# A change to a kernel

A Trainium2 kernel in Tile. Each change is traced through the code before it is run; then its result is given, and at the end why.

## The inputs

From the reference program:

~~~python
D_MODEL = 1024
BATCH = 1
SEQ = 2048
DEPTH = 1
CHUNK = 64
MEM_LEN = 256
FOX_HEADS = 8
FOX_HEAD_DIM = 64
FOX_WIDTH = FOX_HEADS * FOX_HEAD_DIM
POOL_WIDTH = D_MODEL - FOX_WIDTH
POOL_WINDOWS = (2, 4, 8, 16)
POOL_GROUPS = len(POOL_WINDOWS)
POOL_GROUP_DIM = POOL_WIDTH // POOL_GROUPS
IN_COLS = 3 * FOX_WIDTH + POOL_WIDTH + FOX_HEADS
MEM_HEADS = 4
MEM_HEAD_DIM = 128
MEM_WIDTH = MEM_HEADS * MEM_HEAD_DIM
D_FF = ((-(-8 * D_MODEL // 3) + 255) // 256) * 256
Q_BLOCK = 128
EPS = 1e-6
kernel_name = "fox_pool_hybrid_encoder"
_drawn_inputs = setup_inputs
def setup_inputs(seed: int = 0) -> dict:
    key = jax.random.key(seed)
    ks = jax.random.split(key, 24)
    f32 = jnp.float32
    D = D_MODEL
    def nrm(k, shape, fan_in):
        return jax.random.normal(k, shape, f32) * (fan_in ** -0.5)
    def gain(k, shape):
        return 1.0 + 0.05 * jax.random.normal(k, shape, f32)
    return {
        "x": jax.random.normal(ks[0], (BATCH, SEQ, D), f32),
        "mem": jax.random.normal(ks[1], (BATCH, MEM_LEN, D), f32),
        "g_mix": gain(ks[2], (DEPTH, D)),
        "w_in": nrm(ks[3], (DEPTH, D, IN_COLS), D),
        "b_forget": 3.0 + 0.5 * jax.random.normal(ks[4], (DEPTH, FOX_HEADS), f32),
        "g_q_fox": gain(ks[5], (DEPTH, FOX_HEAD_DIM)),
        "g_k_fox": gain(ks[6], (DEPTH, FOX_HEAD_DIM)),
        "w_pool": nrm(ks[7], (DEPTH, POOL_GROUPS, POOL_GROUP_DIM, POOL_GROUP_DIM), POOL_GROUP_DIM),
        "pool_scale": gain(ks[8], (DEPTH, POOL_WIDTH)),
        "w_out": nrm(ks[9], (DEPTH, D, D), D),
        "g_mem_q": gain(ks[10], (DEPTH, D)),
        "g_mem_kv": gain(ks[11], (DEPTH, D)),
        "w_mem_q": nrm(ks[12], (DEPTH, D, MEM_WIDTH), D),
        "w_mem_kv": nrm(ks[13], (DEPTH, D, 2 * MEM_WIDTH), D),
        "g_q_mem": gain(ks[14], (DEPTH, MEM_HEAD_DIM)),
        "g_k_mem": gain(ks[15], (DEPTH, MEM_HEAD_DIM)),
        "w_mem_out": nrm(ks[16], (DEPTH, MEM_WIDTH, D), MEM_WIDTH),
        "g_ffn": gain(ks[17], (DEPTH, D)),
        "w_gate_up": nrm(ks[18], (DEPTH, D, 2 * D_FF), D),
        "w_down": nrm(ks[19], (DEPTH, D_FF, D), D_FF),
    }
def setup_inputs(seed=0):
    import zlib
    import numpy as np
    out = dict(_drawn_inputs(seed))
    spreads = {}
    factors = {'g_q_fox': 6.075,
     'g_k_fox': 5.966,
     'g_mem_q': 8.0,
     'g_mem_kv': 8.0,
     'g_q_mem': 8.0,
     'g_k_mem': 8.0,
     'g_ffn': 8.0}
    for name, (base, spread) in spreads.items():
        noise = np.random.default_rng([zlib.crc32(name.encode()), seed]).standard_normal(out[name].shape)
        drawn = base * np.exp(spread * noise) if base else spread * noise
        out[name] = __import__('jax').numpy.asarray(drawn.astype(out[name].dtype))
    for name, factor in factors.items():
        out[name] = (out[name] * factor).astype(out[name].dtype)
    return out
~~~

## The kernel

This version passes the check below. Parts that the changes do not touch are left out, as marked.

~~~python
from contextlib import ExitStack
import concourse.bass as bass
import concourse.tile as tile
from concourse import mybir
from concourse.masks import make_identity
from concourse._compat import with_exitstack
F32 = mybir.dt.float32
F32R = mybir.dt.float32r
AF = mybir.ActivationFunctionType
ALU = mybir.AluOpType
AX = mybir.AxisListType
PSUM = bass.MemoryType.PSUM
DRAM = bass.MemoryType.DRAM
P = 128
S = 2048
D = 1024
KD = D // P
NT = S // P
# ... lines 19 to 25 left out
MW = MH * P
FF = 2816
NF = FF // P
# ... lines 29 to 33 left out
def block_kernel(ctx: ExitStack, tc: tile.TileContext, x, xT, memT, cols, rows, w_qkvf, w_p, w_pool, w_out,
                 w_mem_q, w_mem_kv, w_mem_out, w_gu, w_down, g_ffn_row, out):
    nc = tc.nc
    EN = mybir.EngineType
    in_order = lambda *more: tc.manual_schedule(engines={EN.PE, *more})
    act, dve, pool, pe, sp = nc.scalar, nc.vector, nc.gpsimd, nc.tensor, nc.sync
    def opened(stack, name, bufs=1, **kw):
# ... lines 41 to 43 left out
    def sub_hi(lo, src, hi, eng=None):
        (eng or dve).tensor_tensor(out=lo, in0=src, in1=f(hi), op=ALU.subtract)
    def mm3(ps, st, mv, first, last, goes_on=False):
        (sh, sl), (mh, ml) = st, mv
        pe.matmul(ps, lhsT=sh, rhs=mh, start=first, stop=False, skip_group_check=goes_on)
        pe.matmul(ps, lhsT=sh, rhs=ml, start=False, stop=False, skip_group_check=goes_on)
        pe.matmul(ps, lhsT=sl, rhs=mh, start=False, stop=last, skip_group_check=goes_on)
# ... lines 51 to 58 left out
    dr = opened(ctx, "dr", space=DRAM)
# ... lines 60 to 91 left out
    h2d = [dr.tile([P, D], F32, name=f"h2d{n}") for n in range(NT)]
    xTk = xT.rearrange("(k p) t -> p k t", p=P)
    B = 256
# ... lines 95 to 102 left out
    class Slots:
# ... lines 104 to 106 left out
        def take(self, dt):
            n = self.free.pop(0)
            return n, self.pl.tile(self.shape, dt, tag=f"{self.name}{n}", name=f"{self.name}{n}", bufs=1)
    xsl = Slots(xp, [P, 2, B], "xl", 9)
    xlow = []
    def x_load(b, src=xTk, qs=range(4)):
        while len(xlow) > 4:
            xsl.free.append(xlow.pop(0))
        tiles = []
# ... lines 116 to 120 left out
    def x_split(tiles, part=None, qs=range(4)):
        for q in qs:
# ... lines 123 to 130 left out
            m, lo = xsl.take(F32R)
# ... lines 132 to 137 left out
    def x_parts(tiles):
        return tuple(zip(*(x_part(tiles, k) for k in range(KD))))
    def split_gain(hi, lo, raw, gain):
        act.activation(hi, raw, AF.Copy, scale=gain)
        dve.scalar_tensor_tensor(out=lo, in0=raw, scalar=gain, in1=f(hi), op0=ALU.mult, op1=ALU.subtract)
    def split(hi, lo, raw, gain=None, eng=None):
        if gain is None:
            act.copy(hi, raw)
            sub_hi(lo, raw, hi, eng)
        else:
            split_gain(hi, lo, raw, gain)
# ... lines 149 to 153 left out
    with ExitStack() as c0:
# ... lines 155 to 157 left out
        def token_sums(part):
            ssp = tpp.tile([P, 2], F32, tag="ss", name="ss", bufs=1)
            for j in range(2):
                for c in range(2):
                    pe.matmul(ssp[:, j:j + 1], lhsT=part[:, c, j * P:(j + 1) * P], rhs=ones[:, 0:1], start=c == 0,
# ... lines 163 to 170 left out
        first = in_order(EN.DVE, EN.Activation, EN.Pool, EN.SP)
        first.__enter__()
# ... lines 173 to 178 left out
        def load_kv(k):
            wk[k] = w_in_hi(k, F32)[:, :2 * MW]
            sp.dma_start(wk[k], w_mem_kv[k * P:(k + 1) * P, :])
        def split_kv(k):
            t_ = slab(k % 3, dt=F32R)
            hi, lo = t_[:, :2 * MW], t_[:, 2 * MW:]
            split(hi, lo, wk[k], g_mem_kv[:, k:k + 1])
            return hi, lo
        def load_w_in(k):
            n, raw = wsl.take(F32) if k < KD - 1 else (None, slab(3))
            w_raw[k] = n, raw[:, :QKVF]
            sp.dma_start(w_raw[k][1], w_qkvf[k * P:(k + 1) * P, :])
        def split_w_in(k):
            n, raw = w_raw[k]
            whi[k] = w_in_hi(k, F32R)
            wlo[k] = wsl.take(F32R)[1]
            split(whi[k][:], wlo[k][:], raw, g_mix[:, k:k + 1])
            wsl.free.append(n)
# ... lines 197 to 201 left out
        mpart = xp.tile([P, 2, B], F32, tag="part", name="part", bufs=1)
        mr = cst.tile([P, 2], F32, name="mr")
        for k in range(KD):
# ... lines 205 to 210 left out
            for m in range(2):
                ms_ = slice(m * P, (m + 1) * P)
                for a in range(2):
                    as_ = slice(a * MW, (a + 1) * MW)
                    mm3(kv[m][a][:], (mh[:, ms_], ml[:, ms_]), (wh[:, as_], wl[:, as_]), k == 0, k == KD - 1)
# ... lines 216 to 224 left out
            if k == 5:
                part = xp.tile([P, 2, B], F32, tag="part", name="part", bufs=1)
                x_split(xt, part[:])
# ... lines 228 to 232 left out
        mks, msk = ([zp.tile([P, MH, P], F32, tag="st", name="mks", bufs=4) for _ in range(2)] for _ in range(2))
# ... lines 234 to 236 left out
        for n in range(2, 4):
            sp.dma_start(mkvd[n], f(mkv[n]))
        kvs.close()
        def mem_key_norms():
            for m in range(2):
                act.activation(msk[m][:], mks[m][:], AF.Square)
                ms = zp.tile([P, MH], F32, tag="mkms", name="mkms", bufs=2)
                dve.tensor_reduce(out=ms[:], in_=msk[m][:], axis=AX.X, op=ALU.add)
# ... lines 245 to 248 left out
        def mem_keys():
            for m in range(2):
# ... lines 251 to 253 left out
                ms_ = slice(m * P, (m + 1) * P)
                split_gain(mkh[:, :, ms_], mkl[:, :, ms_], tp[:], gk_mem)
            for n in range(2):
                sp.dma_start(mkvd[n], f(mkv[n]))
        with ExitStack() as c1:
            zpp = opened(xstack, "zpp", space=PSUM)
            def project(i, j, hs, ls, ns, k_outer=False):
                zps = {n: zpp.tile([P, ZB], F32, tag="z", name="zps", bufs=4) for n in ns}
                ts = slice(j * P, (j + 1) * P)
                for k, n in ([(k, n) for k in range(KD) for n in ns] if k_outer else [(k, n) for n in ns for k in range(KD)]):
                    sl = slice(n * ZB, (n + 1) * ZB)
                    mm3(zps[n][:], (hs[k][:, ts], ls[k][:, ts]), (whi[k][:, sl], wlo[k][:, sl]), k == 0, k == KD - 1)
# ... lines 266 to 271 left out
            ssp = token_sums(part)
# ... lines 273 to 277 left out
            def normed_heads(i, z):
# ... lines 279 to 283 left out
                sp.dma_start(vd[:, :, i, :].rearrange("h p c -> p h c"), vq[:, :1024].rearrange("p (h c) -> p h c", h=H))
                dve.tensor_tensor(out=fl[:, :, i], in0=z[:, 1536:1544], in1=bfor, op=ALU.add)
# ... lines 286 to 289 left out
                dve.tensor_reduce(out=ms[:], in_=qf, axis=AX.X, op=ALU.add)
# ... lines 291 to 304 left out
            def to_heads(i, zr, qs):
                for q in qs:
# ... lines 307 to 312 left out
                    sp.dma_start(qkT[q][:, :, i * P:(i + 1) * P].rearrange("h p t -> p h t"), st[:])
            wp = opened(lstack, "wp")
            def project_p(hs, ls, zs, ks):
                per = NG // len(zs)
                for k, g in ([(k, g) for k in ks for g in range(NG)] if per == 1 else
                             [(k, g) for g in range(NG) for k in ks]):
                    mm3(zs[g // per][:, g % per], (wph[k][:, g * P:(g + 1) * P], wpl[k][:, g * P:(g + 1) * P]),
                        (hs[k], ls[k]), k == 0, k == KD - 1)
            def load_w_p(pl, k):
# ... lines 322 to 324 left out
                sp.dma_start(w_raw[k], w_p[k * P:(k + 1) * P, :])
            def split_w_p(k):
                split(wph[k][:], wpl[k][:], w_raw[k], g_mix[:, k:k + 1])
# ... lines 328 to 330 left out
            for b in range(NB):
                hs, ls = x_parts(xt)
                for j in range(2):
# ... lines 334 to 340 left out
                    else:
# ... lines 342 to 346 left out
                        if j == 0:
                            ssp = token_sums(part)
                        zps.update(project(i, j, hs, ls, range(1, 4)))
# ... lines 350 to 356 left out
                    if j == 0:
                        if b + 1 < NB:
                            part = xp.tile([P, 2, B], F32, tag="part", name="part", bufs=1)
                            x_split(xt, part[:])
# ... lines 361 to 365 left out
            zs = [zpp.tile([P, 2, B], F32, tag="z", name="zp", bufs=4) for _ in range(NG)]
            to_heads(NT - 2, zr, (3,))
# ... lines 368 to 377 left out
            to_heads(NT - 1, zr, range(4))
            first.__exit__(None, None, None)
    cdr = cd[:].rearrange("(h i) t -> h (i t)", h=H)
    def load_values(h):
        v = hp.tile([P, NT, P], F32R, tag="v", name="v", bufs=2)
        sp.dma_start(f(v[:]), vd[h])
        return v
    def load_head(h, pl, queue=sp):
# ... lines 386 to 393 left out
    with xstack:
        wq_ = opened(xstack, "wo_pool", side="right")
        pt = opened(xstack, "pt", side="right")
        def load_split(pl, src, name, eng=None):
            hi = pl.tile([P, 512], F32R, name=name + "h")
            lo = pl.tile([P, 512], F32R, name=name + "l")
            raw = zp.tile([P, 4, P], F32, tag="st", name="wr", bufs=4)
            sp.dma_start(raw[:] if len(src.shape) == 3 else raw[:].rearrange("p a c -> p (a c)"), src)
            split(hi[:], lo[:], raw[:].rearrange("p a c -> p (a c)"), eng=eng)
            return hi, lo
# ... lines 404 to 415 left out
        def windows(b, zs, rb, prev):
            pT = pt.tile([P, NG, HIS + B], F32, tag="pT", name="pT", bufs=2)
            if prev is None:
                pool.memset(pT[:, :, :HIS], 0.0)
            else:
                dve.tensor_copy(pT[:, :, :HIS], prev[:, :, B:B + HIS])
            per = NG // len(zs)
            for i, z in enumerate(zs):
# ... lines 424 to 427 left out
            for st in range(NG):
# ... lines 429 to 431 left out
                dve.tensor_tensor(out=nx[:, st:, lead:], in0=cur[:, st:, lead:],
                                   in1=cur[:, st:, lead - sh:HIS + B - sh], op=ALU.add)
                dve.scalar_tensor_tensor(out=mixed[:, st], in0=nx[:, st, HIS:], scalar=1.0 / (2 * sh),
                                         in1=pT[:, st, HIS:], op0=ALU.mult, op1=ALU.subtract)
                if b == 0:
                    dve.tensor_tensor(out=mixed[:, st, :HIS], in0=nx[:, st, HIS:2 * HIS], in1=pinv[:, st],
                                      op=ALU.mult)
                    dve.tensor_tensor(out=mixed[:, st, :HIS], in0=mixed[:, st, :HIS], in1=pT[:, st, HIS:2 * HIS],
                                      op=ALU.subtract)
# ... lines 441 to 446 left out
        def pooled(mxh, mxl):
            poh = pt.tile([P, NG, B], F32R, tag="poh", name="poh")
            pol = pt.tile([P, NG, B], F32R, tag="pol", name="pol")
            for i in range(2):
                op = zpp.tile([P, 2, B], F32, tag="z", name="op", bufs=4)
                for j in range(2):
                    g = 2 * i + j
                    mm3(op[:, j], (wph2[:, g], wpl2[:, g]), (mxh[:, g], mxl[:, g]), True, True)
# ... lines 455 to 458 left out
        def out_pool(b, poh, pol):
            for j in range(2):
                i = 2 * b + j
                ts = slice(j * P, (j + 1) * P)
                xr = pt.tile([P, D], F32, tag="xr", name="xr", bufs=4)
                sp.dma_start(xr[:], x[i * P:(i + 1) * P, :])
                for a in range(2):
                    ps = tpp.tile([P, 512], F32, tag="tp", name="oo", bufs=3)
                    for g in range(NG):
                        mm3(ps[:], (poh[:, g, ts], pol[:, g, ts]), (wop[g, a][0][:], wop[g, a][1][:]),
                            g == 0, g == NG - 1)
                    as_ = slice(a * 512, (a + 1) * 512)
                    dve.tensor_tensor(out=xr[:, as_], in0=ps[:], in1=xr[:, as_], op=ALU.add)
                pool.dma_start(h1d[i][:], xr[:])
        def cumulated():
            HN = H * NT
# ... lines 475 to 480 left out
            dve.scalar_tensor_tensor(out=e[:], in0=mn[:], scalar=2.0, in1=flv, op0=ALU.mult, op1=ALU.subtract)
            act.activation(e[:], e[:], AF.Exp)
            act.activation(e[:], e[:], AF.Ln, bias=ones[:, 0:1], scale=1.0)
            dve.tensor_tensor(out=e[:], in0=mn[:], in1=e[:], op=ALU.subtract)
            tots = pt.tile([P, H, NT], F32, name="tots")
            car = pt.tile([P, H, NT], F32, name="car")
# ... lines 487 to 490 left out
            for i in range(1, NT):
                pool.tensor_tensor(out=car[:, :, i:i + 1], in0=car[:, :, i - 1:i], in1=tots[:, :, i - 1:i], op=ALU.add)
            yield
            loc = tpp.tile([P, HN], F32, tag="ss", name="loc", bufs=1)
            pe.matmul(loc[:], lhsT=utri[:], rhs=e[:], start=True, stop=True)
            dve.tensor_tensor(out=e[:], in0=loc[:], in1=car[:].rearrange("p h i -> p (h i)"), op=ALU.add)
            yield
# ... lines 498 to 500 left out
            sp.dma_start(cd[:], mn[:])
            yield
        with in_order():
            prev, mxs, pos, cum = None, {}, {}, cumulated()
            for n in range(NB + 2):
                if n < NB:
# ... lines 507 to 509 left out
                    else:
                        zs = [zpp.tile([P, 2, B], F32, tag="z", name="zp", bufs=4) for _ in range(2)]
# ... lines 512 to 523 left out
                    if 1 <= n <= 3:
                        next(cum)
                    prev, *mxs[n] = windows(n, zs, rb, prev)
                if n == 5:
                    head0 = load_head(0, hpa)
                if n == NB:
                    lstack.close()
                    hp = opened(hps, "hp")
                    v0 = load_values(0)
                if n - 2 >= 0:
                    out_pool(n - 2, *pos.pop(n - 2))
                if 0 <= n - 1 < NB:
                    pos[n - 1] = pooled(*mxs.pop(n - 1))
# ... lines 537 to 545 left out
    def load_cat(i):
        c = hp.tile([P, NT, P], F32R, tag="v", name="v", bufs=2)
        cats[i] = c[:, :NG], c[:, NG:2 * NG], f(c[:, 2 * NG:3 * NG])
        sp.dma_start(cats[i][2], catT[i // 4][:, i % 4 * P:(i % 4 + 1) * P].rearrange("(k p) t -> p k t", p=P))
    def split_cat(i):
        hi, lo, raw = cats[i]
        dve.tensor_copy(hi, raw)
        sub_hi(lo, raw, hi)
    with ExitStack() as c0:
# ... lines 555 to 560 left out
        def later(n, fn):
            due.append([n, fn])
# ... lines 563 to 568 left out
        def score_items(unit):
# ... lines 570 to 574 left out
            for q in range(4):
# ... lines 576 to 578 left out
                unit["rows"].append(s)
                cm = hp.tile([P, 512], F32, tag="cm", name="cm", bufs=3)
                w_ = (q + 1) * P
                pool.affine_select(out=cm[:, :w_], in_=cb[:, 512 * b:512 * b + w_], pattern=[[-1, w_]],
                                   compare_op=ALU.is_ge, fill=BIG, base=q * P, channel_multiplier=1)
                mx = tpool.tile([P, 5], F32, tag="mx", name="mx", bufs=8)
                for c in range(b + 1):
                    w = min(512, n - 512 * c)
                    wn = max(256, w)
                    cs = slice(512 * c, 512 * c + w)
                    ps = sps.tile([P, 512], F32, tag="s", name="sps", bufs=3)
                    for a, kk in enumerate((kh, kl)):
                        pe.matmul(ps[:, :wn], lhsT=qs[:, i * P:(i + 1) * P], rhs=kk[:, 512 * c:512 * c + wn],
                                  start=(a == 0), stop=(a == 1))
                    dve.tensor_tensor_reduce(out=s[:, cs], in0=ps[:, :w], in1=(cm[:, :w] if c == b else cb[:, cs]),
                                             scale=1.0, scalar=BIG, op0=ALU.add, op1=ALU.min, accum_out=mx[:, c:c + 1])
                    if c == b:
                        ng = mx[:, 4:5] if b else mx[:, 0:1]
                        if b:
                            later(3, lambda mx=mx, ng=ng: dve.tensor_reduce(out=ng, in_=mx[:, :b + 1], axis=AX.X,
                                                                             op=ALU.min))
                        def expo(s=s, l=l, q=q, ng=ng, n=n, g=0):
                            w2 = min(1024, n - 1024 * g)
                            sl = slice(1024 * g, 1024 * g + w2)
# ... lines 603 to 606 left out
                    yield True
            later(EX + X2 + INV, lambda: inverse(unit))
        def inverse(unit):
# ... lines 610 to 612 left out
            pool.tensor_tensor(out=li[:], in0=l[:, :, 0], in1=l[:, :, 1], op=ALU.add)
            dve.reciprocal(li[:], li[:])
            sp.dma_start(ld[4 * h + b].rearrange("q t -> t q"), li[:])
            later(BACK, lambda: inverse_back(unit))
        def inverse_back(unit):
            h, b = unit["u"]
            unit["lb"] = lbs = tpool.tile([DH, 512], F32, tag="lbs", name="lbs", bufs=3)
            sp.dma_start(lbs[:], ld[4 * h + b].rearrange("q t -> (q t)").partition_broadcast(DH))
        def finish(unit, acc):
# ... lines 622 to 624 left out
            dve.tensor_tensor(out=fo[:], in0=acc[:DH, :], in1=fo[:], op=ALU.add)
# ... lines 626 to 631 left out
        def value_items(unit):
# ... lines 633 to 637 left out
            state = dict(n=0)
# ... lines 639 to 643 left out
            def step(flush=False):
# ... lines 645 to 649 left out
            for j in range(nk):
# ... lines 651 to 660 left out
                sl = slice(q0 * P, 512)
# ... lines 662 to 672 left out
                wait.append([lag, (j, qa, ph, pl)])
                step()
                yield True
            def drain():
                step(True)
# ... lines 678 to 680 left out
        units = [dict(u=(h, b)) for h in range(H) for b in range(NT // 4)]
# ... lines 682 to 685 left out
        def load_w_of():
            parts = halves(hpa)
            for n, (hi, lo) in enumerate(parts):
                wof[n // 2, n % 2] = hi, lo
                def load(n=n, hi=hi, lo=lo):
                    g, a = n // 2, n % 2
                    raw = spool.tile([P, 512], F32, tag="s0", name="wofr", bufs=4)
                    sp.dma_start(raw[:], w_out[g * P:(g + 1) * P, a * 512:(a + 1) * 512])
                    later(14, lambda: split(hi, lo, raw[:], eng=pool))
                later(4 + 4 * n, load)
        def load_w_q():
            parts = halves(hpb)
            for c in range(4):
                raw = spool.tile([P, 1024], F32, tag="s1", name="wqr", bufs=4)
                sp.dma_start(raw[:].rearrange("p (k c) -> p k c", k=2),
                             w_mem_q[c * 2 * P:(c + 1) * 2 * P, :].rearrange("(k p) c -> p k c", p=P))
                for n in range(2 * c, 2 * c + 2):
                    wq[n] = hi, lo = parts[n]
                    job = lambda hi=hi, lo=lo, n=n, v=raw[:, n % 2 * 512:(n % 2 + 1) * 512]: \
                          split(hi, lo, v, g_mem_q[:, n:n + 1])
                    if n < 2:
                        later(8 + 2 * n, job)
                    else:
                        rest.append(job)
        def all_scores():
            for un in units:
# ... lines 712 to 717 left out
                yield from score_items(un)
# ... lines 719 to 721 left out
        def all_values():
            for un in units:
                yield from value_items(un)
        with in_order(EN.DVE, EN.Activation):
            sg, vg = all_scores(), all_values()
            lead, more = 0, True
            while True:
                if more and lead < LEAD:
                    n = next(sg, None)
                    more = n is not None
                    lead += more
                else:
                    n = next(vg, None)
                    if n is None:
                        break
                    lead -= 1
                tick()
            while due:
                tick()
    def turn(bank, src, n, hi, lo, gain=None):
        for q in range(0, n, 4):
            tp = bank()
            for e_ in range(4):
                pe.transpose(tp[:, e_], src[:, q + e_], ident[:])
            if gain is None:
                act.copy(hi(q), tp[:])
                sub_hi(lo(q), tp[:], hi(q))
            else:
                act.activation(hi(q), tp[:], AF.Copy, scale=gain)
                dve.scalar_tensor_tensor(out=lo(q), in0=tp[:], scalar=gain, in1=f(hi(q)), op0=ALU.mult,
                                         op1=ALU.subtract)
    FT = 512
# ... lines 754 to 759 stand in the diff
        n = SLABS.index(op)
        hi, lo = (slab(2 * (n % 2) + c, (hpa, hpb)[n // 2], F32R) for c in range(2))
        ops[op] = [(hi[:, j * FT:(j + 1) * FT], lo[:, j * FT:(j + 1) * FT]) for j in range(4)]
    def token_ops(ps_, j, raw, sums, names, eng=dve):
        x = dict(zip(("x11", "x12", "x21", "x22"), raw))
        for n, nm in enumerate(("x11", "x12", "x21", "x22")):
            sp.dma_start(x[nm], hTd[2 * ps_ + n // 2][j + 4 * (n % 2)])
        tt = lambda o, p_, q_, op, e_=dve: e_.tensor_tensor(out=o, in0=p_, in1=q_, op=op)
        put = lambda nm, v: split(*ops[nm][j], v) if nm in names else None
        put("x11", x["x11"])
        put("x12", x["x12"])
        s1, s2 = sums
        tt(s1, x["x21"], x["x22"], ALU.add)
        tt(s2, s1, x["x11"], ALU.subtract)
        put("s2", s2)
        put("s1", s1)
        put("x22", x["x22"])
        tt(x["x21"], x["x11"], x["x21"], ALU.subtract, eng)
        tt(x["x12"], x["x12"], s2, ALU.subtract, eng)
        for nm, v in (("s3", x["x21"]), ("s4", x["x12"])):
            if nm in names:
                put(nm, v)
            else:
                pool.dma_start(late_d[nm][j][:], v)
    LATE = 4
    def turn_normed(i, q, hn, tp):
        for e_ in range(4):
            pe.transpose(tp[:, e_], hn[:, e_ * P:(e_ + 1) * P], ident[:])
        st = hp.tile([P, 4, P], F32, tag="cm", name="hst", bufs=3)
        dve.tensor_tensor(out=st[:], in0=tp[:], in1=gffn[:, q:q + 4].unsqueeze(2).to_broadcast([P, 4, P]), op=ALU.mult)
        pool.dma_start(hTd[i // 4][q:q + 4, :, i % 4 * P:(i % 4 + 1) * P].rearrange("k p t -> p k t"), st[:])
    def raw_in_v(j):
        v = hp.tile([P, 4, FT], F32, tag="v", name="xraw", bufs=2)
        return [v[:, n] for n in range(4)], [hp.tile([P, FT], F32, tag="cm", name="xsum", bufs=3)[:] for _ in range(2)]
    with ExitStack() as c0:
# ... lines 795 to 799 left out
        def h1t(i):
            h1 = tk.tile([P, D], F32, tag="h1", name="h1", bufs=6)
            sp.dma_start(h1[:], h1d[i][:])
            return h1
        h1s = {}
        def load_tile(i):
            h1s[i] = h1t(i)
            for c in (i, i + 1):
                if c < NT and c not in cats:
                    load_cat(c)
                    split_cat(c)
        def out_fox(i, a):
            h1, (hi, lo, _) = h1s[i], cats[i]
            ps = bigp.tile([P, 512], F32, tag="mm", name="mmps", bufs=2)
            for g in range(NG):
                mm3(ps[:], (hi[:, g], lo[:, g]), wof[g, a], g == 0, g == NG - 1)
            as_ = slice(a * 512, (a + 1) * 512)
            dve.tensor_tensor(out=h1[:, as_], in0=ps[:], in1=h1[:, as_], op=ALU.add)
        def transposed(src, n, hi, lo, gain=None):
            turn(lambda: bigp.tile([P, 4, P], F32, tag="tp", name="tp2", bufs=2), src, n, hi, lo, gain)
# ... lines 820 to 830 left out
        def query_norm(r, hTh, hTl):
            ps = bigp.tile([P, 512], F32, tag="mm", name="mmps", bufs=2)
            for k in range(KD):
                mm3(ps[:], (hTh[:, k], hTl[:, k]), wq[k], k == 0, k == KD - 1)
            mq = hp.tile([P, MH, P], F32, tag="cm", name="mq", bufs=3)
            act.activation(mq[:].rearrange("p h d -> p (h d)"), ps[:], AF.Copy, scale=r[:])
            sq = hp.tile([P, MH, P], F32, tag="cm", name="mqsq", bufs=3)
            act.activation(sq[:], mq[:], AF.Square)
            ms4 = tk.tile([P, MH], F32, tag="ms4", name="ms4", bufs=2)
            dve.tensor_reduce(out=ms4[:], in_=sq[:], axis=AX.X, op=ALU.add)
# ... lines 841 to 849 left out
        def softmax(mqh, mql):
            sc = bigp.tile([P, MH, MEM], F32, tag="sc", name="scps", bufs=1)
            for h in range(MH):
                mm3(sc[:, h], (mqh[:, h], mql[:, h]), (mkh[:, h], mkl[:, h]), True, True)
            ng = tk.tile([P, MH], F32, tag="ng4", name="ng4", bufs=2)
            dve.tensor_reduce(out=ng[:], in_=sc[:], axis=AX.X, op=ALU.max, negate=True)
# ... lines 856 to 862 left out
        def weights_tm(pm, pTh, pTl, j):
            ts = slice(j * P, (j + 1) * P)
            transposed(pm[:].rearrange("p h (m t) -> p (h m) t", m=2), 2 * MH,
                       lambda q: pTh[:].rearrange("p h m t -> p (h m) t")[:, q:q + 4, ts],
                       lambda q: pTl[:].rearrange("p h m t -> p (h m) t")[:, q:q + 4, ts])
        def mem_values(pTh, pTl):
            moh = tk.tile([P, MH, B], F32R, tag="moh", name="moh", bufs=1)
            mol = tk.tile([P, MH, B], F32R, tag="mol", name="mol", bufs=1)
            for h2 in range(2):
                mo = bigp.tile([P, 2, B], F32, tag="mo", name="mops", bufs=2)
                for e_ in range(2):
                    h = 2 * h2 + e_
                    hs_ = slice(h * P, (h + 1) * P)
                    for m in range(2):
                        mm3(mo[:, e_], (mvh[:, m, hs_], mvl[:, m, hs_]), (pTh[:, h, m], pTl[:, h, m]), m == 0, m == 1)
# ... lines 878 to 880 left out
        def mem_out(i, h1, mo, a):
            ts = slice((i % 2) * P, (i % 2 + 1) * P)
            as_ = slice(a * 512, (a + 1) * 512)
            ps = bigp.tile([P, 512], F32, tag="mm", name="mmps", bufs=2)
            for k in range(MH):
                mm3(ps[:], (mo[0][:, k, ts], mo[1][:, k, ts]), (wm[k, a][0][:], wm[k, a][1][:]),
                    k == 0, k == MH - 1)
            dve.tensor_tensor(out=h1[:, as_], in0=ps[:], in1=h1[:, as_], op=ALU.add)
            if a == 1:
                pool.dma_start(h2d[i][:], h1[:])
                if i >= NT - LATE:
# ... lines 892 to 900 left out
        def ffn_turn(i):
            hn = hns.pop(i)
            for q in range(0, KD, 4):
                turn_normed(i, q, hn[:, q * P:(q + 4) * P], bigp.tile([P, 4, P], F32, tag="tp", name="tp2", bufs=2))
        with in_order(EN.SP):
            qd, mqd, qtd, pmd, pts, mod = {}, {}, {}, {}, {}, {}
            for n in range(2):
# ... lines 908 to 910 left out
                if n == 0:
                    for job in rest:
                        job()
# ... lines 914 to 918 left out
            for n in range(NT + 1):
                if n < NT:
                    mqd[n] = query_norm(*qd.pop(n))
                if n - 5 in hns and n < NT:
# ... lines 923 to 925 left out
                if i < NT and i not in h1s:
# ... lines 927 to 930 left out
                if n < 2:
                    for e_ in range(2 * n, 2 * n + 2):
                        sp.dma_start(f(mkv[e_][:]), mkvd[e_])
                elif n < 4:
                    for h in range(2 * n - 4, 2 * n - 2):
                        for a in range(2):
                            wm[h, a] = hi, lo = [w4.tile([P, 512], F32R, name=f"wm{h}{a}{c}") for c in "hl"]
                            raw = hp.tile([P, 512], F32, tag="cm", name="wmr", bufs=3)
                            sp.dma_start(raw[:], w_mem_out[h * P:(h + 1) * P, a * 512:(a + 1) * 512])
                            split(hi[:], lo[:], raw[:])
                i = n - 3
                if i % 2 == 1 and 0 <= i < NT:
                    mod[i // 2] = mem_values(*pts.pop(i // 2))
                i = n - 1
                if 0 <= i < NT:
                    pmd[i] = softmax(*qtd.pop(i))
                i = n - 2
                if 0 <= i < NT:
                    if i % 2 == 0:
                        pts[i // 2] = [tk.tile([P, MH, 2, B], F32R, tag=t, name=t, bufs=1) for t in ("pTh", "pTl")]
                    weights_tm(pmd.pop(i), *pts[i // 2], i % 2)
                i = n - 4
                if ahead:
                    out_fox(n + 2, 0)
                elif i < NT:
                    mem_out(i, h1s[i], mod[i // 2], 0)
                if n + 1 < NT:
                    qd[n + 1] = query(h1s[n + 1])
                if ahead:
                    out_fox(n + 2, 1)
                elif i < NT:
                    mem_out(i, h1s.pop(i), mod[i // 2], 1)
                if n < NT:
                    qtd[n] = query_t(mqd.pop(n))
                if n == NT - 1:
                    for op in SLABS:
                        slab_op(op)
                for j in range(max(0, 2 * (n - NT + 1)), 2 * (n - NT + 2)):
                    token_ops(0, j, *raw_in_v(j), SLABS, pool)
            out_mem = lambda i, a: mem_out(i, h1s[i], mod[i // 2], a)
            out_mem(NT - 3, 0)
            weights_tm(pmd.pop(NT - 1), *pts[NT // 2 - 1], 1)
            out_mem(NT - 3, 1)
            ffn_turn(NT - 5)
            mod[NT // 2 - 1] = mem_values(*pts.pop(NT // 2 - 1))
            for i in range(NT - 2, NT):
                for a in range(2):
                    out_mem(i, a)
# ... lines 979 to 997 stand in the diff
            for a, hv in enumerate(halves):
                sp.dma_start(hv, h2d[i][:, a * FT:(a + 1) * FT])
                act.activation(bank(6 + a), hv, AF.Square, scale=1.0 / 32.0, accum_out=ms[:, a:a + 1])
            pool.tensor_tensor(out=ms[:, 0:1], in0=ms[:, 0:1], in1=ms[:, 1:2], op=ALU.add)
            r = fb.tile([P, 1], F32, tag="fr", name="fr", bufs=2)
            rsqrt(r[:], ms[:, 0:1])
            for hv in halves:
                act.activation(hv, hv, AF.Copy, scale=r[:])
            def turns_():
                for a, hv in enumerate(halves):
                    turn_normed(i, 4 * a, hv, bank(6 + a).rearrange("p (k t) -> p k t", k=4))
            return turns_
        def raw_in_t(j):
            return [temp("xr") for _ in range(4)], [hp.tile([P, FT], F32, tag="cm", name="xsum", bufs=3)[:]
                                                    for _ in range(2)]
        def weight_ops(t):
            raw = hp.tile([P, KD, 2, P], F32, tag="v", name="graw", bufs=2)
            sp.dma_start(raw[:], w_gu[t].rearrange("p (k a c) -> p k a c", k=KD, a=2))
            b = {(kh, a): raw[:, 4 * kh:4 * kh + 4, a] for kh in range(2) for a in range(2)}
            quad = lambda v: v.rearrange("p (k c) -> p k c", k=4)
            sum_ = lambda n: quad(hp.tile([P, FT], F32, tag="cm", name=n, bufs=3)[:])
            w = {}
            def put(nm, v):
                w[nm] = hi, lo = word(), word()
                split(quad(hi), quad(lo), v)
            sub = lambda o, p_, q_: dve.tensor_tensor(out=o, in0=p_, in1=q_, op=ALU.subtract)
            put("b11", b[0, 0])
            put("b21", b[1, 0])
            t1 = sum_("t1")
            sub(t1, b[0, 1], b[0, 0])
            t2 = sum_("t2")
            sub(t2, b[1, 1], t1)
            put("t2", t2)
# ... lines 1031 to 1076 stand in the diff
                    act.copy(cur["s2"], a)
                    product(b, w["t1"], "s1", True)
                    product(a, w["t3"], "s3", False)
                    cur["s3"] = temp("s3")
# ... lines 1081 to 1136 stand in the diff
    col = lambda v, n: v.reshape(n, P).T
    pinv = np.zeros((NG, 16), np.float32)
    for g in range(NG):
        w = 2 << g
        pinv[g] = np.float32(1.0) / np.minimum(np.arange(16) + 1, w).astype(np.float32)
    w_in = a["w_in"][0]
    gu = a["w_gate_up"][0].reshape(KD, P, 2, NF, P)
    wd = a["w_down"][0]
    cols = [col(a["g_mix"][0], 8), col(a["g_mem_q"][0], 8), col(a["g_mem_kv"][0], 8),
            col(a["pool_scale"][0], 4), col(a["g_q_mem"][0], 1), col(a["g_k_mem"][0], 1), np.zeros((P, 2), np.float32)]
    rows = [a["g_q_fox"][0], a["g_k_fox"][0], a["b_forget"][0], pinv.reshape(-1)]
    arr = {
        "x": a["x"][0], "xT": a["x"][0].T, "memT": a["mem"][0].T,
        "cols": np.concatenate(cols, axis=1), "rows": np.concatenate(rows),
        "w_qkvf": np.concatenate([w_in[:, :3 * FOXW], w_in[:, 3 * FOXW + POOLW:]], axis=1),
        "w_p": w_in[:, 3 * FOXW:3 * FOXW + POOLW],
        "w_pool": a["w_pool"][0], "w_out": a["w_out"][0], "w_mem_q": a["w_mem_q"][0],
        "w_mem_kv": a["w_mem_kv"][0], "w_mem_out": a["w_mem_out"][0],
        "w_gu": gu.transpose(3, 1, 0, 2, 4).reshape(NF, P, KD * 2 * P),
        "w_down": wd.reshape(FF, 2, 512).transpose(1, 0, 2),
        "g_ffn_row": a["g_ffn"][0],
    }
    return {k: np.ascontiguousarray(v) for k, v in arr.items()}
def kernel(**inputs):
    import concourse.bacc as _bacc
    from concourse.bass_utils import run_bass_kernel_spmd as _run
    nc = _bacc.Bacc("TRN2", target_bir_lowering=False, num_devices=1)
    arrays, args = {}, []
    for name, a in _laid_out(inputs).items():
        arrays[f"in_{name}_dram"] = a
        args.append(nc.dram_tensor(f"in_{name}_dram", a.shape, mybir.dt.from_np(a.dtype), kind="ExternalInput").ap())
    args.append(nc.dram_tensor("out_0_dram", (S, D), F32, kind="ExternalOutput").ap())
# ... lines 1169 to 1172 left out
~~~

## The check

Each version is built for the chip and then run in the instruction-level simulator with its race detector on. The run must end, and the outputs must be finite and agree with the reference within bounds. A version can fail by a data race, a semaphore race, a deadlock, NaN or inf, wrong values, a read of memory that it has not written, or a refusal by the build. The simulator fills memory that was never written with NaN and refuses most reads of bytes that still belong to an earlier tile. Tile gives a tile its slot at its first write; tiles of one tag take their slots in the order in which the code first writes them, while other ready work may be reordered; a deadlock over slots is found when the kernel is built. The race detector takes semaphore waits and drains, with what follows from them, as order. Queue order serves between TensorE's matmuls and transposes, except in the row-tile case below; on another engine it does not order a compute instruction's write after an earlier compute instruction's read, whatever the distance. It also counts as data races, when nothing orders them, two engines on one PSUM bank and 32-partition quadrant, reads included; two matmuls from different row tiles of one tiling mode into one bank and quadrant; and two Pool instructions in which different Q7 cores both read or both write the same 16 partitions, the cores being counted from each operand's start partition. A wait on an engine's compute instruction covers its earlier compute instructions. Most reads of SBUF or PSUM bytes last written under another tensor's name are refused, padding included.

## Change 1, to the kernel above

~~~diff
--- before.py
+++ after.py
@@ -754,6 +754,10 @@
     hTd = [dr.tile([KD, P, FT], F32, name=f"hTd{n}") for n in range(S // FT)]
     actd = [[dr.tile([P, FT], F32, name=f"act{t}b{n}") for n in range(S // FT)] for t in range(NF)]
     SLABS = ("x11", "x12", "s2", "s1")
+    NK = NF // 2
+    wsum = [{f"t{n}": dr.tile([P, FT], F32, name=f"wt{n}k{k}") for n in range(1, 5)} for k in range(NK)]
+    act_sum = [[{f"s{n}": dr.tile([P, FT], F32, name=f"as{n}k{k}p{p_}") for n in range(1, 5)} for k in range(NK)]
+               for p_ in range(2)]
     late_d = {op: [dr.tile([P, FT], F32, name=f"{op}d{j}") for j in range(4)] for op in ("s3", "s4")}
     ops = {}
     def slab_op(op):
@@ -979,19 +983,22 @@
     with hps, ExitStack() as c0:
         fb = opened(c0, "ffb")
         fps = opened(c0, "fps", space=PSUM)
-        word = lambda: fb.tile([P, FT], F32R, tag="w", name="fw", bufs=28)[:]
-        temp = lambda n: fb.tile([P, FT], F32, tag="t", name=n, bufs=7)[:]
+        word = lambda: fb.tile([P, FT], F32R, tag="w", name="fw", bufs=16)[:]
+        temp = lambda n: fb.tile([P, FT], F32, tag="t", name=n, bufs=14)[:]
         bank = lambda n: fps.tile([P, FT], F32, tag=f"bk{n}", name=f"bk{n}", bufs=1)[:]
         OPS = ("x11", "x12", "s2", "s1", "s3", "s4", "x22")
         def late_ops():
             for op in OPS[4:]:
                 ops[op] = [tuple(fb.tile([P, FT], F32R, tag=f"{op}{c}{j}", name=f"{op}{c}{j}", bufs=1)[:]
                                  for c in "hl") for j in range(4)]
+        def load_late(op):
+            late_raw[op] = [temp("xr") for _ in range(4)]
+            for j in range(4):
+                sp.dma_start(late_raw[op][j], hTd[1][j + 4] if op == "x22" else late_d[op][j][:])
         def put_late(op):
             for j in range(4):
-                raw = temp("xr")
-                sp.dma_start(raw, hTd[1][j + 4] if op == "x22" else late_d[op][j][:])
-                split(*ops[op][j], raw)
+                split(*ops[op][j], late_raw[op][j])
+        late_raw = {}
         def late_tile(i):
             halves = [temp("h2") for _ in range(2)]
             ms = fb.tile([P, 2], F32, tag="fms", name="fms", bufs=2)
@@ -1031,46 +1038,79 @@
             put("t1", t1)
             sub(b[0, 1], b[1, 1], b[0, 1])
             put("t3", b[0, 1])
-            put("b22", b[1, 1])
             t4 = sum_("t4")
             sub(t4, b[1, 0], t2)
             put("t4", t4)
+            put("b22", b[1, 1])
             return w
+        def down_sums(k):
+            raw = fb.tile([P, 4, FT], F32, tag="wd", name="wdr", bufs=1)
+            for c in range(2):
+                sp.dma_start(raw[:, 2 * c:2 * c + 2],
+                             w_down[:, (2 * k + c) * P:(2 * k + c + 1) * P, :].rearrange("a p c -> p a c"))
+            b11, b12, b21, b22 = (raw[:, n] for n in range(4))
+            sub = lambda o, p_, q_: pool.tensor_tensor(out=o, in0=p_, in1=q_, op=ALU.subtract)
+            t3 = temp("t3")
+            sub(t3, b22, b12)
+            sub(b12, b12, b11)
+            sub(b22, b22, b12)
+            sub(b21, b21, b22)
+            for nm, v in (("t3", t3), ("t1", b12), ("t2", b22), ("t4", b21)):
+                pool.dma_start(wsum[k][nm][:], v)
+        def act_sums(ps_, k, blocks, names):
+            to = lambda nm: act_sum[ps_][k][nm]
+            for nm in names:
+                p_, q_, op = dict(s3=("a11", "a21", ALU.subtract), s1=("a21", "a22", ALU.add),
+                                  s2=("s1", "a11", ALU.subtract), s4=("a12", "s2", ALU.subtract))[nm]
+                blocks[nm] = temp(nm)
+                pool.tensor_tensor(out=blocks[nm], in0=blocks[p_], in1=blocks[q_], op=op)
+                pool.dma_start(to(nm)[:], blocks[nm])
         def product(ps, wop, xop, first):
             for j in range(4):
                 cs = slice(j * P, (j + 1) * P)
                 mm3(ps, (wop[0][:, cs], wop[1][:, cs]), ops_now[xop][j], first and j == 0, j == 3, not first)
-        def gate_up(ps_, between):
+        def gate_up(ps_, between, follow, turned=0):
             prev = None
+            blocks = {}
             for t in range(NF + 1):
                 cur = None
                 if t < NF:
-                    if (t, 0) in between:
-                        between[t, 0]()
+                    for job in between.get((t, 0), ()):
+                        job()
                     w = weight_ops(t)
-                    if (t, 1) in between:
-                        between[t, 1]()
-                    a, b, c = (bank(3 * (t % 2) + n) for n in range(3))
+                    for job in between.get((t, 1), ()):
+                        job()
+                    a, b, c = (bank(3 * ((t + turned) % 2) + n) for n in range(3))
                     cur = dict(t=t, w=w, a=a, b=b)
                     product(a, w["b11"], "x11", True)
                     s1 = temp("s1")
                     act.copy(s1, a)
+                else:
+                    next(follow)
                 if prev:
+                    k, odd = divmod(prev["t"], 2)
                     product(prev["a"], prev["w"]["t4"], "x22", False)
                     g1 = temp("g1")
                     act.activation(g1, prev["a"], AF.Silu)
                     dve.tensor_tensor(out=prev["s3"], in0=prev["s3"], in1=g1, op=ALU.mult)
+                    blocks["a22" if odd else "a21"] = prev["s3"]
                     pool.dma_start(actd[prev["t"]][2 * ps_ + 1][:], prev["s3"])
+                    if odd:
+                        act_sums(ps_, k, blocks, ("s1", "s2"))
                 if cur:
                     product(c, w["b21"], "x12", True)
                     dve.tensor_tensor(out=s1, in0=c, in1=s1, op=ALU.add)
                     act.activation(s1, s1, AF.Silu)
                     cur["s1"] = s1
+                else:
+                    next(follow)
                 if prev:
                     product(prev["b"], prev["w"]["b22"], "s4", False)
                     dve.tensor_tensor(out=prev["s2"], in0=prev["b"], in1=prev["s2"], op=ALU.add)
                     dve.tensor_tensor(out=prev["s2"], in0=prev["s2"], in1=prev["s1"], op=ALU.mult)
+                    blocks["a12" if odd else "a11"] = prev["s2"]
                     pool.dma_start(actd[prev["t"]][2 * ps_][:], prev["s2"])
+                    act_sums(ps_, k, blocks, ("s4",) if odd else ("s3",))
                 if cur:
                     product(a, w["t2"], "s2", False)
                     cur["s2"] = temp("s2")
@@ -1081,56 +1121,90 @@
                     act.copy(cur["s3"], a)
                     dve.tensor_tensor(out=cur["s3"], in0=b, in1=cur["s3"], op=ALU.add)
                 prev = cur
-        def down(n, between):
-            ps = [bank(m) for m in range(8)]
-            ws, os_ = {}, {}
-            def part(t, j, a):
-                xh, xl, w = ws[t]
-                ts = slice(j * P, (j + 1) * P)
-                mm3(ps[2 * j + a], (xh[:, ts], xl[:, ts]), w[a], t == 0, t == NF - 1)
-            for t in range(NF):
-                if t in between:
-                    between[t]()
-                raw = hp.tile([P, 4, FT], F32, tag="v", name="draw", bufs=2)
-                sp.dma_start(raw[:, :2], w_down[:, t * P:(t + 1) * P, :].rearrange("a p c -> p a c"))
-                sp.dma_start(raw[:, 2], actd[t][n][:])
-                tiles = [(word(), word()) for _ in range(3)]
-                for (hi, lo), m in zip(tiles, (2, 0, 1)):
-                    split(hi, lo, raw[:, m])
-                ws[t] = (*tiles[0], tiles[1:])
-                if t < NF - TAIL:
-                    for j in range(4):
-                        for a in range(2):
-                            part(t, j, a)
-            for j in range(4):
-                i = 4 * n + j
-                for a in range(2):
-                    as_ = slice(a * 512, (a + 1) * 512)
+        def down(ps_, between):
+            X, Y = (0, 1, 2, 6), (3, 4, 5, 7)
+            wd = lambda a, odd: lambda k: w_down[a, (2 * k + odd) * P:(2 * k + odd + 1) * P, :]
+            ad = lambda half, odd: lambda k: actd[2 * k + odd][2 * ps_ + half][:]
+            ws = lambda nm: lambda k: wsum[k][nm][:]
+            as_ = lambda nm: lambda k: act_sum[ps_][k][nm][:]
+            products = ((ad(0, 0), wd(0, 0), X, True, "11"), (ad(0, 1), wd(0, 1), Y, True, "11"),
+                        (as_("s2"), ws("t2"), X, False, "12"), (as_("s1"), ws("t1"), Y, True, "22"),
+                        (as_("s3"), ws("t3"), X, False, "22"), (as_("s4"), wd(1, 1), Y, False, "12"),
+                        (ad(1, 1), ws("t4"), X, False, "21"))
+            outs = {}
+            step, raw = 0, None
+            for n, (xs, wsrc, banks, begins, to) in enumerate(products):
+                ps = [bank(m) for m in banks] if begins else held[banks]
+                if begins:
+                    held = {**(held if n else {}), banks: ps}
+                last = n == len(products) - 1
+                place = lambda j: (slice((4 * (2 * ps_ + int(to[0]) - 1) + j) * P, (4 * (2 * ps_ + int(to[0]) - 1) + j + 1) * P),
+                                   slice((int(to[1]) - 1) * FT, int(to[1]) * FT))
+                def part(j, k, x, w):
+                    mm3(ps[j], (x[0][:, j * P:(j + 1) * P], x[1][:, j * P:(j + 1) * P]), w,
+                        begins and k == 0, k == NK - 1, not begins)
+                def residual(j):
                     o = temp("o")
-                    sp.dma_start(o, h2d[i][:, as_])
-                    for t in range(NF - TAIL, NF):
-                        part(t, j, a)
-                    dve.tensor_tensor(out=o, in0=ps[2 * j + a], in1=o, op=ALU.add)
-                    pool.dma_start(out[i * P:(i + 1) * P, as_], o)
+                    rows_, cs = place(j)
+                    sp.dma_start(o, h2d[rows_.start // P][:, cs])
+                    return o
+                def take(j, fresh):
+                    o = outs[to][j]
+                    dve.tensor_tensor(out=o, in0=ps[j], in1=o, op=ALU.add)
+                    if not fresh or to == "21":
+                        rows_, cs = place(j)
+                        pool.dma_start(out[rows_, cs], o)
+                fresh = to not in outs
+                kept = {}
+                for k in range(NK):
+                    for job in between.get(step, ()):
+                        job()
+                    if step % 2 == 0:
+                        raw = hp.tile([P, 4, FT], F32, tag="v", name="draw", bufs=2)
+                    m = 2 * (step % 2)
+                    x, w = (word(), word()), (word(), word())
+                    sp.dma_start(raw[:, m], xs(k))
+                    sp.dma_start(raw[:, m + 1], wsrc(k))
+                    split(*x, raw[:, m])
+                    split(*w, raw[:, m + 1])
+                    if fresh and k == NK - 3:
+                        outs[to] = [residual(j) for j in range(4)]
+                    if last and k >= NK - TAIL:
+                        kept[k] = x, w
+                    else:
+                        for j in range(4):
+                            part(j, k, x, w)
+                    step += 1
+                    if not last or k < NK - 1:
+                        yield
+                for j in range(4):
+                    for k, (x, w) in kept.items():
+                        part(j, k, x, w)
+                    take(j, fresh)
+            yield
         TAIL = 3
         with in_order(EN.SP):
             late_ops()
             turns = {}
-            first = {(0, 1): lambda: (put_late("s3"), put_late("x22")), (1, 1): lambda: put_late("s4")}
+            early = {(0, 1): [lambda: [load_late(op) for op in ("s3", "x22", "s4")], lambda: put_late("s3"),
+                               lambda: put_late("x22")], (1, 1): [lambda: put_late("s4")]}
             for n in range(LATE):
-                first[4 + 2 * n, 1] = lambda n=n: turns.update({n: late_tile(NT - LATE + n)})
-                first[5 + 2 * n, 1] = lambda n=n: turns.pop(n)()
+                early[4 + 2 * n, 1] = [lambda n=n: turns.update({n: late_tile(NT - LATE + n)})]
+                early[5 + 2 * n, 1] = [lambda n=n: turns.pop(n)()]
+            for k in range(NK):
+                early.setdefault((2 * k + 1, 0), []).append(lambda k=k: down_sums(k))
+            def next_ops(j):
+                if j == 0:
+                    for op in SLABS:
+                        slab_op(op)
+                    late_ops()
+                token_ops(1, j, *raw_in_t(j), OPS)
             for ps_ in range(2):
                 ops_now = dict(ops)
-                gate_up(ps_, first if ps_ == 0 else {})
-                def next_ops(j):
-                    if j == 0:
-                        for op in SLABS:
-                            slab_op(op)
-                        late_ops()
-                    token_ops(1, j, *raw_in_t(j), OPS)
-                down(2 * ps_, {})
-                down(2 * ps_ + 1, {3 + 4 * j: (lambda j=j: next_ops(j)) for j in range(4)} if ps_ == 0 else {})
+                after = down(ps_, {20 + 14 * j: [lambda j=j: next_ops(j)] for j in range(4)} if ps_ == 0 else {})
+                gate_up(ps_, early if ps_ == 0 else {}, after, ps_)
+                for _ in after:
+                    pass
 def _laid_out(inp):
     import numpy as np
     a = {k: np.asarray(v) for k, v in inp.items()}
~~~

### Trace

**Step 1. The diff in order.**
- DRAM: new tiles `wsum[k]["t1".."t4"]` and `act_sum[p][k]["s1".."s4"]`, with NK = 11.
- Tag "w" goes from 28 to 16 bufs, tag "t" from 7 to 14.
- `put_late` is divided into `load_late` (SP loads of 12 "xr" temps) and the splits.
- `weight_ops`: `put("b22")` moves behind `put("t4")`.
- New `down_sums` (tag "wd", one 8 KiB buffer, Pool subtracts, Pool DMAs) and `act_sums` (Pool, temps, Pool DMAs).
- `gate_up` takes `follow` and `turned`. Its banks become `3 * ((t + turned) % 2) + n`, and the last trip calls `next(follow)` twice.
- `down` becomes a generator with seven products over bank sets X = (0,1,2,6) and Y = (3,4,5,7).
- The driver makes `after = down(...)`, calls `gate_up(ps_, ..., after, ps_)` and then drains `after`.

**Step 2. Space.** The "w" tag gives back 12 × 2 KiB = 24 KiB. The "t" tag takes 7 × 2 = 14 KiB and "wd" takes 8 KiB. The net is 2 KiB less per partition in this pool, so there is no growth. The new DRAM tiles use no SBUF.

**Step 3. Do 16 "w" slots suffice in `gate_up`?**
- `weight_ops` writes 7 pairs, 14 tiles. At trip t+1 the pairs t4 and b22 of trip t are still due, which is 4 tiles, so 12 remain for the first six pairs of t+1.
- The seventh pair, b22, needs two more. These come at the latest when `product(prev["a"], prev["w"]["t4"], ...)` is done.
- Of this trip's products, only `product(a, w["b11"], ...)` stands ahead of that one on PE, and b11 is the first pair written. The moved `put("b22")` is therefore what makes 16 enough.
- ACT and DVE are outside this `in_order(EN.SP)`, so a split that waits need not block `act.copy(s1, a)`. The count holds.

**Step 4. Tag "t" with 14 slots.**
- `load_late` takes 12, and s1 and s2 of trip 0 make 14. The s3 temp takes a slot that `put_late("s3")` frees.
- That split reads into `ops["s3"]`, whose tiles come from `late_ops`, so nothing in it needs a later temp.
- In `down`, "12" and "22" can hold 4 + 4 residual temps together while `next_ops` takes 4 more "xr". That is 12 of 14. No shortage appears.

**Step 5. New operands and first writers.**
- `down_sums` and `act_sums` use Pool on SBUF tiles only. The block a22 is the old `prev["s3"]` after its multiply, and a12 is `prev["s2"]`.
- For k, s3 is made when t = 2k, from a11 and a21. s1 and s2 follow at t = 2k+1, once a22 exists, then s4 with a12. Each name is put in `blocks` before use.
- `wsum[k]` is written at (2k+1, 0) for k = 0..10 during pass 0, ahead of its first read in `down`. The DRAM reads are under the same tile names, so Tile sees the dependence.

**Step 6. PSUM accumulation inside `down`.**
- Product 0 starts X. It stops at k = 10, is read by `take`, and product 2 goes on with `begins` False.
- `mm3` gives `start=False` and `skip_group_check=True` there. The Trainium skill's PSUM page allows a synchronised read of a partial sum in the middle of a group, and the has_written bits stay set.
- Product 3 begins Y anew through new `bank(m)` tiles, after "11" on Y has been taken. PE meets product 1's matmuls before product 3's, and the reader is DVE, so this hand-over resolves.

**Step 7. The hand-over from `gate_up` to `down`, pass 0.**
- `turned` = 0. Trip t = 21 has (21 + 0) % 2 = 1, so its a, b, c are banks 3, 4, 5. Trip 20 had banks 0, 1, 2.
- On trip t = 22, `cur` is None and `next(follow)` runs first. It reaches `ps = [bank(m) for m in banks]` with X = (0,1,2,6) and `part(j, 0, x, w)` for j = 0..3.
- The last uses of trip 20's banks 0 and 1 are in trip 21's code, that of bank 2 in trip 20's own, ahead on PE. Bank 6 was last used by `late_tile`/`turn_normed` at trip 11. All four slots become free with no later PE work, and pass 0 goes through.

**Step 8. From `down` back to `gate_up`, pass 1, first trips.** `turned` = 1, so trip 0 has (0 + 1) % 2 = 1 and banks 3, 4, 5. Y was taken after product 5. Trip 1 uses banks 0, 1, 2, which the last `take` on X frees. Both are met.

**Step 9. The hand-over in pass 1: are X's banks free again?**
- Trip t = 21 now has (21 + 1) % 2 = 0, so `a, b, c = bank(0), bank(1), bank(2)`. These are `prev["a"]` = bk0 and `prev["b"]` = bk1 when t = 22 starts.
- On t = 22 the code order on PE is:
  1. `next(follow)` → `part(0, 0, ...)`, the first write of a *new* bk0 tile; part 1 does the same with bk1 and part 2 with bk2.
  2. `product(prev["a"], prev["w"]["t4"], "x22", False)`, which still accumulates on the *old* bk0 tile, then `act.activation(g1, prev["a"], AF.Silu)`.
  3. The second `next(follow)`, then `product(prev["b"], ...)` on the old bk1 tile.
- `bank` has `bufs=1` per tag. The new bk0 tile gets its slot only when the old one is released, and that release depends on all accessors of the old tile, item 2 included.
- `X, Y` does not depend on `ps_`, and NF = 22 is even, so `turned` alone flips the last trip onto X's banks.

**Step 10. Could the scheduler move item 2 ahead?** `with in_order(EN.SP)` is `tc.manual_schedule(engines={EN.PE, EN.SP})`, so PE keeps the code order. The first matmul of `follow` waits for a release that needs a matmul behind it on the same queue. The cycle is closed on every schedule.

**Step 11. Remaining places.** The call `gate_up(ps_, early if ps_ == 0 else {}, after, ps_)` does hand 1 to `turned` in pass 1. `follow` is a generator whose first body runs at the first `next`, and the fault needs just that one call. No data-dependent branch avoids it.

**Step 12. Weighing.** Space, word and temp slots, operand legality and the accumulation flags show no fault. The slot cycle on bk0 (and on bk1) at t = 22 of pass 1 is certain. It is met while the kernel is being built, ahead of any simulated value or race. The forecast is a deadlock over PSUM slots.

Verdict before the run: it deadlocks (chance of passing: 4 in 100).

### Result

The version deadlocked.

~~~text
DeadlockException: Deadlock detected!
Tile draw_24208 (needed by I-24213, InstDMACopy from kernel.py::1166) is waiting for a slot of tag 'v' of pool 'hp' (bufs=2); all of that tag's slots are held by draw_24118, draw_24163.
Tile bk0_24029 (needed by I-24044, InstMatmult from kernel.py::48) is waiting for a slot of tag 'bk0' (without tag= or offset=, a tile's tag is its name) of pool 'fps' (bufs=1); all of that tag's slots are held by bk0_23923.
Tile fw_24141 (needed by I-24147, InstTensorCopy from kernel.py::145) is waiting for a slot of tag 'w' of pool 'ffb' (bufs=16); all of that tag's slots are held by fw_23915, fw_23916, fw_23919, fw_23920, fw_24034, fw_24035, fw_24036, fw_24037, fw_24078, fw_24079, fw_24080, fw_24081, fw_24119, fw_24120, fw_24121, fw_24122.
If the tiles on a line above must be live at the same time, raise bufs= for their tag or give some of them another tag.
  line 1243, in kernel: with tile.TileContext(nc) as tc:
~~~

## Trying a fix

Step 9 found this fault: bk0_24029, wanted by matmul I-24044, is the new tile of `follow`, and bk0_23923 is `prev["a"]` of trip 21. Pass 1 has to begin `down` on the other bank set; `turned` can stay.

~~~diff
--- before.py
+++ after.py
@@ -1123,5 +1123,5 @@
                 prev = cur
         def down(ps_, between):
-            X, Y = (0, 1, 2, 6), (3, 4, 5, 7)
+            X, Y = ((3, 4, 5, 7), (0, 1, 2, 6)) if ps_ else ((0, 1, 2, 6), (3, 4, 5, 7))
             wd = lambda a, odd: lambda k: w_down[a, (2 * k + odd) * P:(2 * k + odd + 1) * P, :]
             ad = lambda half, odd: lambda k: actd[2 * k + odd][2 * ps_ + half][:]
~~~

In pass 1 trip 20 used banks 3, 4, 5 and trip 21 holds 0, 1, 2, so the first product now finds its banks free. The second starts eleven steps in, behind every gate product. Pass 0 is unchanged, and no slot count or space grows. Words at trip 22 are at most 4 + 4 + 4 of 16. What remains is the accuracy of the second seven-product scheme, whose sums work out algebraically, or a race hidden by the build failure. Chance of passing: 85 in 100.

The patched version passed the check.

The run confirms that the slot cycle is gone and that nothing hidden behind it fails the check; the patched version was not run on a chip. The patch cures the fault and gives up no overlap. Passing 0 as `turned` would also break the cycle, but then trip 0 of pass 1 waits for the last `take` on X. "Words at trip 22 are at most 4 + 4 + 4 of 16" is false: the failing build held all 16, because splits of later steps may run ahead.

## Why change 1 failed

The deciding rule comes from the code and the message: `bufs=1` gives one slot, `in_order(EN.SP)` keeps PE in code order, and a new tile's first write waits for a release that here needs a later PE matmul. The "w" and "v" lines are likely consequences, since those tiles wait behind the blocked matmuls.

Before the change, `down` was called only after `gate_up` had returned, so every gate matmul stood ahead of its first write to a bank. In pass 0 of the change, trip 21 sits on banks 3, 4 and 5, away from X.

On a chip. The build stops while the instructions are being ordered, so no program exists and nothing reaches a chip.

The trace in hindsight. The forecast was right. Steps 9 and 10 decided it: the bank parity of trip 21 in pass 1, and PE's fixed order.

Step 5 is wrong by one trip where it says "s3 is made when t = 2k" and "s1 and s2 follow at t = 2k+1". `act_sums` works on `prev["t"]`, so the trips are 2k+1 and 2k+2; the use order it claims still holds.

Step 3's "The moved `put("b22")` is therefore what makes 16 enough" does not follow. With b22 put before t4 the first six pairs also take twelve slots, and the two for the seventh come free at the latest with the same t4 product, so the count is the same in either order.

Step 4 counts too little for "No shortage appears": the t3 temp of `down_sums` and the temps of `act_sums` are missing. Its conclusion holds all the same, since the patched version passed with the same 14 slots.

To carry over. When a generator's matmuls are interleaved into the last trip of a loop under a fixed PE order, work out for each pass which PSUM slots that trip still holds. Check that no first write that needs one of those slots stands on PE ahead of a matmul that the old tile's release needs.
